# A change to a kernel

A Trainium2 kernel in Tile. Each change is traced through the code before it is run; then its result is given, and at the end why.

## The inputs

From the reference program:

~~~python
D_MODEL = 1024
BATCH = 1
SEQ = 256
DEPTH = 1
GRID_W = 64
CTX_LEN = 256
ATTN_WIDTH = 512
N_HEADS = 8
N_KV_HEADS = 2
HEAD_DIM = ATTN_WIDTH // N_HEADS
KV_REP = N_HEADS // N_KV_HEADS
KV_WIDTH = N_KV_HEADS * HEAD_DIM
CONV_WIDTH = D_MODEL - ATTN_WIDTH
CONV_HEADS = 8
CONV_K = 3
MIX_WIDTH = ATTN_WIDTH + CONV_WIDTH
IN_COLS = ATTN_WIDTH + 2 * KV_WIDTH + 3 * CONV_WIDTH
ROPE_THETA = 10000.0
ROPE_AXIS_DIM = HEAD_DIM // 2
ROPE_FREQS = ROPE_AXIS_DIM // 2
Q_BLOCK = 128
N_GROUPS = 4
EXPERTS_PER_GROUP = 8
N_EXPERTS = N_GROUPS * EXPERTS_PER_GROUP
TOP_K = 2
D_EXPERT = 768
MOE_BLOCK = 128
N_MOD = 6
EPS = 1e-6
CHUNK = 64
D_FF = 2816
FFN_RES_WEIGHT = 0.5
ADA_SUBLAYERS = 3
ADA_WIDTH = ADA_SUBLAYERS * 3 * D_MODEL
MLA_HEADS = 8
MLA_Q_RANK = 256
MLA_KV_RANK = 128
MLA_NOPE = 64
MLA_ROPE = 32
MLA_V = 64
CA_HEADS = 8
CA_HEAD_DIM = 64
CA_LEFT_CHUNKS = 8
CA_BAND = CA_LEFT_CHUNKS + 1
MAX_REL_DIST = 256
CA_WIDTH = CA_HEADS * CA_HEAD_DIM
NEG_INF = -1e30
def setup_inputs(seed=0):
    out = dict(first_inputs(seed))
    for name, value in second_inputs(seed + 1).items():
        if name != "x":
            out[name + "_2"] = value
    return out
def setup_inputs(seed=0):
    import zlib
    import numpy as np
    out = dict(_drawn_inputs(seed))
    spreads = {}
    factors = {'norm1_g': 4.949,
     'q_norm_g': 8.0,
     'k_norm_g': 8.0,
     'attn_out_g': 6.32,
     'conv_out_g': 8.0,
     'norm2_g': 4.715,
     'final_g': 2.836,
     'mla_q_norm_2': 8.0,
     'mla_kv_norm_2': 2.829,
     'rel_bias_2': 4.384,
     'ffn2_norm_2': 3.848}
    for name, (base, spread) in spreads.items():
        noise = np.random.default_rng([zlib.crc32(name.encode()), seed]).standard_normal(out[name].shape)
        drawn = base * np.exp(spread * noise) if base else spread * noise
        out[name] = __import__('jax').numpy.asarray(drawn.astype(out[name].dtype))
    for name, factor in factors.items():
        out[name] = (out[name] * factor).astype(out[name].dtype)
    return out
~~~

## The kernel

This version passes the check below. Parts that the changes do not touch are left out, as marked.

~~~python
import math
from contextlib import ExitStack
import numpy as np
import concourse.bass as bass
import concourse.tile as tile
from concourse import mybir
from concourse.bass import ds
from concourse._compat import with_exitstack
F32 = mybir.dt.float32
F32R = mybir.dt.float32r
I32 = mybir.dt.int32
AF = mybir.ActivationFunctionType
OP = mybir.AluOpType
AX = mybir.AxisListType
PSUM = bass.MemoryType.PSUM
DRAM = bass.MemoryType.DRAM
P = 128
D = 1024
KD = D // P
T = 256
EPS = 1e-6
NEG = -1e30
THETA = 10000.0
SCRATCH = 1024
_COLS = {}
def _const_table():
    parts = []
    def add(name, a):
        a = np.asarray(a, np.float32)
        _COLS[name] = (sum(p.shape[1] for p in parts), a.shape[1])
        parts.append(a)
# ... lines 32 to 50 left out
    return np.concatenate(parts, axis=1).astype(np.float32), n_keep
CONST, N_KEEP = _const_table()
_VEC = {}
def _layout(inputs):
    parts = []
    def add(name, *vs):
        a = np.concatenate([np.reshape(v, (-1, P)) for v in vs], axis=0).T
        _VEC[name] = (sum(p.shape[1] for p in parts), a.shape[1])
        parts.append(a)
    I = inputs
# ... lines 61 to 79 left out
    wgr = np.concatenate([I["w_group"][0], I["w_router"][0]], axis=1)
    wgr = np.reshape(wgr, (KD, P, 36)).transpose(1, 0, 2)
# ... lines 82 to 89 left out
def tile_kernel(ctx: ExitStack, tc: tile.TileContext, A: dict, out: bass.AP, dbg=None):
    nc = tc.nc
    SB = dict(reuse_waits="tile")
    def dump(name, t):
        if dbg and name in dbg:
            nc.sync.dma_start(dbg[name], t)
    psum = {}
    def cut(**tags):
        if psum:
            psum["stack"].close()
        psum.clear()
        psum["stack"] = ExitStack()
        ctx.push(psum["stack"].__exit__)
        psum["pool"] = psum["stack"].enter_context(
            tc.tile_pool(name="psum_" + "_".join(tags), bufs=1, space=PSUM, **SB))
        psum["tags"] = tags
    def bank(tag, name):
        return psum["pool"].tile([P, 512], F32, tag=tag, bufs=psum["tags"][tag], name=name)
    def acc_bank(name="acc"):
        return bank("acc", name)
    def mm_bank(name="mm"):
        return bank("mm", name)
    def tp_bank(name="tp"):
        return bank("tp", name)
    cut(mm=6, tp=2)
    def split(hi, lo, src, eng=None):
        nc.scalar.copy(hi, src)
        (eng or nc.vector).tensor_tensor(lo, src, hi.bitcast(F32), op=OP.subtract)
    def mm3(o, sh, sl, mh, ml, start, stop):
        nc.tensor.matmul(o, sh, mh, start=start, stop=False)
        nc.tensor.matmul(o, sh, ml, start=False, stop=False)
        nc.tensor.matmul(o, sl, mh, start=False, stop=stop)
    keep = ctx.enter_context(tc.tile_pool(name="keep", bufs=1))
    small = ctx.enter_context(tc.tile_pool(name="small", bufs=2))
    K = keep.tile([P, N_KEEP], F32, name="K")
    nc.scalar.dma_start(K, A["konst"][:, 0:N_KEEP])
    def kc(name):
        o, n = _COLS[name]
        return K[:, o:o + n]
    ident = kc("ident")
    NV = sum(n for _, n in _VEC.values())
    VEC = keep.tile([P, NV], F32, name="VEC")
    nc.sync.dma_start(VEC, A["vec"])
    def gcol(name):
        o, n = _VEC[name]
        return VEC[:, o:o + n]
    eps = keep.tile([P, 1], F32, name="eps")
    nc.vector.memset(eps, EPS)
    ones = keep.tile([P, P], F32, name="ones")
    nc.gpsimd.memset(ones, 1.0)
    S24 = keep.tile([P, 24], F32, name="S24")
    nc.scalar.activation(S24, VEC[:, 0:24], AF.Silu)
    sc1_, sc2_ = S24[:, 0:8], S24[:, 16:24]
    X = keep.tile([P, 2, D], F32, name="X")
    mods = keep.tile([P, 6, KD], F32, name="mods")
    wides = {}
    def open_wide():
        wides["stack"] = ExitStack()
        ctx.push(wides["stack"].__exit__)
        wides["pool"] = wides["stack"].enter_context(tc.tile_pool(name="wide", bufs=1, **SB))
    def wide(shape, tag, name=None):
        return wides["pool"].tile(shape, F32, tag=tag, bufs=dict(tmp=2, dg=4, full=2, sq=4)[tag], name=name or tag)
    def load_part(pool, W, part):
        raws = []
        for q in range(2):
            raw = pool.tile([P, 4, D], F32, tag="raw", name="raw")
            nc.sync.dma_start(raw, W[q * 512:(q + 1) * 512, part * D:(part + 1) * D]
                              .rearrange("(k p) n -> p k n", p=P))
            raws.append(raw)
        return raws
    def gemv(*args):
        for R in gemv_steps(*args):
            pass
        return R
    def gemv_steps(raws, sT, bias=None, R=None):
        ps = mm_bank("gv")
        if R is None:
            R = wide([P, 512], "tmp", "R")
# ... lines 168 to 180 left out
    def all_sums(acc):
        ps = mm_bank("gv")
        R = wide([P, 512], "tmp", "R")
        for j in range(4):
            nc.tensor.matmul(ps[32 * j:32 * j + 32, :256], ones[:, 0:32], acc[:, 256 * j:256 * j + 256],
                             start=True, stop=True, tile_position=(0, 32 * j))
        nc.scalar.copy(R[:, 0:256], ps[:, :256])
        return R
    def gemv_cols(R):
        tp = tp_bank()
        for half in range(2):
            nc.tensor.transpose(tp[:, half * P:(half + 1) * P], R[:, half * P:(half + 1) * P], ident)
        return tp[:, 0:256].rearrange("p (h m) -> p h m", h=2)
    def jh(c):
        return c.rearrange("p (j h) -> p h j", h=2)
    def gemv_mod(R, dst, b, g=None, col=0):
        nc.vector.tensor_tensor(jh(dst), gemv_cols(R)[:, :, col:col + 97:32], jh(b), op=OP.add)
        if g is not None:
            nc.vector.scalar_tensor_tensor(dst, dst, 1.0, g, op0=OP.add, op1=OP.mult)
    def gemv_modp(R, dst, b, g=None):
        R, m = R[:, 0:256], R[:, 256:512]
        qk = lambda a: a.rearrange("p (q k) -> p q k", k=KD)
        nc.vector.tensor_tensor(qk(m), qk(R), ka("dsel")[:, :, None].to_broadcast([P, 32, KD]), op=OP.mult)
        nc.vector.tensor_reduce(dst, m.rearrange("p (q k) -> p k q", k=KD), axis=AX.X, op=OP.add)
        nc.vector.tensor_tensor(dst, dst, b, op=OP.add)
        if g is not None:
            nc.vector.scalar_tensor_tensor(dst, dst, 1.0, g, op0=OP.add, op1=OP.mult)
    def row_sums(*args):
        for k in row_sums_steps(*args):
            pass
    def row_sums_steps(raws, s, acc, brow=None):
        nc.scalar.activation(acc, raws[0][:, 0], AF.Copy, scale=s[:, 0:1])
        if brow is not None:
            r, row = brow
            nc.vector.tensor_tensor(acc[r:r + 1], acc[r:r + 1], row, op=OP.add)
        for k in range(1, KD):
            nc.vector.scalar_tensor_tensor(acc, raws[k // 4][:, k % 4], s[:, k:k + 1], acc, op0=OP.mult, op1=OP.add)
            yield k
    def sum_cols(acc, dst, b, g=None):
        gemv_mod(all_sums(acc), dst, b, g)
    def sum_bcast(acc):
        for n in sum_bcast_steps(acc):
            pass
    def sum_bcast_steps(acc):
        for n in range(2):
            ns = slice(512 * n, 512 * n + 512)
            ps = mm_bank("bc")
            nc.tensor.matmul(ps, ones, acc[:, ns], start=True, stop=True)
            nc.scalar.copy(acc[:, ns], ps)
            yield n
    def keep_warm(n, src, bank=acc_bank):
        ps = bank("warm")
        for i in range(n):
            nc.tensor.matmul(ps[:, 0:src.shape[-1]], ident, src, start=True, stop=True)
    dry = small.tile([P, 1], F32, name="dry", bufs=1)
    junk = small.tile([P, 512], mybir.dt.bfloat16, name="junk", bufs=1)
    def sumsq(dst, src):
        nc.scalar.activation(junk[:, 0:src.shape[-1]], src, AF.Square, accum_out=dst)
    def diag(r):
        dg = wide([P, P], "dg")
        nc.vector.tensor_scalar(dg, ident, r, None, op0=OP.mult)
        return dg
    def row_rstd(x, r=None):
        s2 = small.tile([P, 2], F32, tag="s2", bufs=4, name="s2")
        if r is None:
            r = small.tile([P, 1], F32, tag="rs", bufs=4, name="rs")
        sumsq(s2[:, 0:1], x[:, 0:512])
        nc.vector.tensor_scalar(s2[:, 0:1], s2[:, 0:1], 1.0 / D, EPS, op0=OP.mult, op1=OP.add)
        sumsq(s2[:, 1:2], x[:, 512:1024])
        nc.scalar.activation(r, s2[:, 1:2], AF.Sqrt, bias=s2[:, 0:1], scale=1.0 / D)
        nc.vector.reciprocal(r, r)
        return r
    def scale_split(hi, lo, src, sc, sh, pool_lo=False):
        full = wide([P, T], "full")
        nc.scalar.activation(hi, src, AF.Identity, bias=sh, scale=sc)
        nc.vector.tensor_scalar(full, src, sc, sh, op0=OP.mult, op1=OP.add)
        (nc.gpsimd if pool_lo else nc.vector).tensor_tensor(lo, full, hi.bitcast(F32), op=OP.subtract)
    def norm_banks(*tags):
        return [bank(tag, "xT") for tag in tags]
    def norm_T(banks, x, t, n, s2=None):
        if s2 is not None:
            sumsq(s2[:, t, n:n + 1], x[:, t, 512 * n:512 * n + 512])
        for k in range(4 * n, 4 * n + 4):
            o = (k % 2) * T + t * P
            nc.tensor.transpose(banks[k // 2][:, o:o + P], x[:, t, k * P:(k + 1) * P], ident)
    def rstd(r, s2, t):
        nc.vector.tensor_scalar(s2[:, t, 0:1], s2[:, t, 0:1], 1.0 / D, EPS, op0=OP.mult, op1=OP.add)
        nc.scalar.activation(r, s2[:, t, 1:2], AF.Sqrt, bias=s2[:, t, 0:1], scale=1.0 / D)
    def norm_rows(rb, r, t):
        nc.vector.reciprocal(r, r)
        nc.tensor.matmul(rb[:, t * P:(t + 1) * P], ones, diag(r), start=True, stop=True)
    def norm_out(banks, rb, scol, bcol, hi, lo):
        rbs = wide([P, T], "sq", "rbs")
        nc.scalar.copy(rbs, rb[:, 0:T])
        fulls = []
        for k in range(KD + 1):
# ... lines 277 to 287 left out
    g_keep = ctx.enter_context(tc.tile_pool(name="g_keep", bufs=1, **SB))
    GT2 = g_keep.tile([P, D], F32, name="GT2")
    GS2 = g_keep.tile([P, D], F32, name="GS2")
    SH2 = g_keep.tile([P, D], F32, name="SH2")
    G1 = g_keep.tile([P, D], F32, name="G1")
    R5 = GT2[:, 768:1024]
    gs2p = g_keep.tile([P, KD], F32, name="gs2p")
    sh2p = g_keep.tile([P, KD], F32, name="sh2p")
    rs = g_keep.tile([P, 2], F32, name="rs")
    open_wide()
    st_ak = ExitStack()
    ak = st_ak.enter_context(tc.tile_pool(name="ak", bufs=1, **SB))
    wgr = ak.tile([P, KD, 36], F32, name="wgr")
    Lc = ak.tile([P, 36], F32, name="Lc")
    def ka(name):
        o, n = _COLS[name]
        return KA[:, o - N_KEEP:o - N_KEEP + n]
    GT1 = G1
    hc = [ak.tile([P, KD, T], F32R, name=n) for n in ("hch", "hcl")]
    mhi, mlo = hc
    qs_ = ak.tile([P, 8, T], F32R, name="qs_")
    C = ak.tile([P, 2, D], F32, name="C")
    KA = ak.tile([P, CONST.shape[1] - N_KEEP], F32, name="KA")
    oT = C[:, 0].rearrange("p (i t) -> p i t", i=4)
    cv = C[:, 1].rearrange("p (i t) -> p i t", i=4)
# ... lines 313 to 316 left out
    rq = ak.tile([P, 2, 4, 2], F32, name="rq")
    st_ring = ExitStack()
    ring = st_ring.enter_context(tc.tile_pool(name="ringA", bufs=5, side="right", **SB))
    st_a1 = ExitStack()
    a1 = st_a1.enter_context(tc.tile_pool(name="a1", bufs=1, **SB))
    nc.sync.dma_start(C, A["ctx"][0].rearrange("(t p) d -> p t d", p=P))
    nc.sync.dma_start(X, A["x"][0].rearrange("(t p) d -> p t d", p=P))
    nc.scalar.dma_start(KA, A["konst"][:, N_KEEP:])
    nc.scalar.dma_start(wgr, A["wgr"])
    Wm, Bm = A["w_mod"][0], A["b_mod"]
    Wa, Ba = A["w_ada_2"][0], A["b_ada_2"]
    BR = ak.tile([P, D], F32, name="BR")
    def brow(j):
        return 32 * j, BR[32 * j:32 * j + 1]
    parts = {i: load_part(ring, Wm, i) for i in range(2)}
    nc.scalar.dma_start(BR[0:97:32, :], Bm[0, 2 * D:6 * D].rearrange("(j n) -> j n", j=4))
    sT1, sT2 = (ak.tile([P, KD, 32], F32, name=f"sT{i}") for i in (1, 2))
    nc.vector.tensor_copy(sT2, sc2_[:, :, None].to_broadcast([P, KD, 32]))
    for i in range(2):
        nc.vector.tensor_copy(sT1[:, :, 16 * i:16 * i + 16], S24[:, 8 * i:8 * i + 8, None].to_broadcast([P, 8, 16]))
    big = a1.tile([P, 16, T], F32, name="big")
    xT = big.rearrange("p (k s) t -> p k s t", s=2)
    for s_, src in ((0, C), (1, X)):
        dg = [diag(row_rstd(src[:, t])) for t in range(2)]
        for k in range(0, KD, 2):
            ps = mm_bank("xT")
            for kk in range(2):
                for t in range(2):
                    nc.tensor.matmul(ps[:, kk * T + t * P:kk * T + (t + 1) * P],
                                     src[:, t, (k + kk) * P:(k + kk + 1) * P], dg[t], start=True, stop=True)
            nc.scalar.copy(xT[:, k:k + 2, s_], ps.rearrange("p (k t) -> p k t", k=2))
    cols = a1.tile([P, 2, 2, KD], F32, name="cols")
    for part in range(2):
        R = gemv(parts.pop(part), sT1)
        v = gemv_cols(R)
        keep_warm((28, 14)[part], R[:, 0:P], mm_bank)
        for i in range(2):
            dst = cols[:, part, i]
            nc.vector.tensor_tensor(jh(dst), v[:, :, 16 * i:16 * i + 97:32], jh(gcol(f"b_mod{part}")), op=OP.add)
            if part:
                nc.vector.scalar_tensor_tensor(dst, dst, 1.0, gcol("norm1_g"), op0=OP.add, op1=OP.mult)
    nc.vector.tensor_copy(sT1[:, :, 16:32], sT1[:, :, 0:16])
    Win = A["w_in"][0]
    gates = [big[:, 4 * i:4 * i + 4] for i in range(3)]
    kv_raw = big[:, 12:16].rearrange("p (a b) t -> p a b t", a=2)
    def load_cols(c0, n, W=Win, pool=None):
        raw = (pool or ring).tile([P, KD, n], F32, tag="raw", name="raw")
        nc.sync.dma_start(raw, W[:, c0:c0 + n].rearrange("(k p) n -> p k n", p=P))
        return raw
    def proj_tile(pool, src, h, o, eng=None):
        wh = pool.tile([P, KD, P], F32R, tag="wh", bufs=2, name="wh")
        wl = pool.tile([P, KD, P], F32R, tag="wl", bufs=2, name="wl")
        if len(src.shape) == 4:
            v = lambda w: w.rearrange("p k (two d) -> p k two d", two=2)
        else:
            v = lambda w: w
        split(v(wh), v(wl), src, eng)
        for hh, oo in zip(h, o):
            for k in range(KD):
                mm3(oo, wh[:, k], wl[:, k], hh[0][:, k], hh[1][:, k], k == 0, k == KD - 1)
    def head_stats(tiles, pool):
        ps = mm_bank("hs")
        for i, sq in enumerate(tiles):
            nc.tensor.matmul(ps[32 * i:32 * i + 32, :T], ka("ind"), sq, start=True, stop=True,
                             tile_position=(0, 32 * i))
        return ps
    def head_rinv(ps, n):
        nc.scalar.activation(rinv[0:32 * n], ps[0:32 * n, :T], AF.Sqrt, bias=eps[0:32 * n])
        nc.vector.reciprocal(rinv[0:32 * n], rinv[0:32 * n])
    def head_bcast(i, n):
        ps = mm_bank("hb")
        nc.tensor.matmul(ps[:, :T], ka(f"bsel{i}")[0:32 * n], rinv[0:32 * n], start=True, stop=True)
        return ps[:, :T]
    def square(src, eng=None):
        sq = wide([P, T], "sq")
        if eng is None:
            nc.scalar.activation(sq, src, AF.Square)
        else:
            eng.tensor_tensor(sq, src, src, op=OP.mult)
        return sq
    def rope(dst, src, cos, sin, pool):
        ps = mm_bank("sw")
        nc.tensor.matmul(ps[:, :T], kc("perm"), src, start=True, stop=True)
        t1 = pool.tile([P, T], F32, tag="rp1", bufs=2, name="rp1")
        t2 = pool.tile([P, T], F32, tag="rp2", bufs=2, name="rp2")
        nc.gpsimd.tensor_tensor(t1, src, cos, op=OP.mult)
        nc.vector.tensor_tensor(t2, ps[:, :T], sin, op=OP.mult)
        nc.gpsimd.tensor_tensor(dst, t1, t2, op=OP.add)
    rawkv = load_cols(512, 256)
    raw_q = load_cols(0, 512)
    hx = [a1.tile([P, KD, T], F32R, name=n) for n in ("hxh", "hxl")]
    for i, h in ((1, hc), (0, hx)):
        for k in range(KD):
            scale_split(h[0][:, k], h[1][:, k], xT[:, k, 1 - i], cols[:, 1, i, k:k + 1], cols[:, 0, i, k:k + 1],
                        k % 3 == 2)
    parts[2] = load_part(ring, Wm, 2)
    for s_ in range(2):
        ps = mm_bank("kv")
        proj_tile(a1, rawkv[:, :, s_ * P:(s_ + 1) * P], [hc, hx], [ps[:, 0:T], ps[:, T:2 * T]], nc.gpsimd)
        nc.scalar.copy(kv_raw[:, s_], ps.rearrange("p (a t) -> p a t", a=2))
    raw_g = {1: load_cols(1280, 512)}
    qg = ak.tile([P, 1], F32, name="qg")
    nc.vector.tensor_scalar(qg, gcol("q_norm_g"), 0.125, None, op0=OP.mult)
    sqs = []
    def q_tile(i):
        ps = mm_bank("q")
        proj_tile(a1, raw_q.rearrange("p k (two i d) -> p k i two d", two=2, i=4)[:, :, i], [hx], [ps[:, 0:T]])
        sqs.append(square(ps[:, :T]))
        qn = a1.tile([P, T], F32, tag="qn", bufs=2, name="qn")
        nc.scalar.activation(qn, ps[:, :T], AF.Copy, scale=qg)
        return qn
    def q_stack(i, src):
        for half in range(2):
            nat, oth = slice(64 * half, 64 * half + 64), slice(64 - 64 * half, 128 - 64 * half)
            nc.scalar.copy(qs_[nat, 4 * half + i], src[nat])
            nc.vector.tensor_tensor(qs_[oth, 4 * half + i], src[nat], qs_[nat, 4 * half + i].bitcast(F32),
                                    op=OP.subtract)
    def q_rope(i):
        rope(qns[i], qns[i], ka("cos1"), ka("sin1"), a1)
        q_stack(i, qns[i])
    def k_stack(c, src):
        cs = slice(c * T, (c + 1) * T)
        for half in range(2):
            nat, oth = slice(64 * half, 64 * half + 64), slice(64 - 64 * half, 128 - 64 * half)
            nc.scalar.copy(khh[nat, half, cs], src[nat])
            nc.scalar.copy(khh[oth, half, cs], src[nat])
            nc.vector.tensor_tensor(klz[nat, half, cs], src[nat], khh[nat, half, cs].bitcast(F32), op=OP.subtract)
    for half in range(2):
        oth = slice(64 - 64 * half, 128 - 64 * half)
        nc.vector.tensor_scalar(klz[oth, half], ones[oth, 0:1].to_broadcast([64, 512]), 0.0, None, op0=OP.mult)
    qns = [q_tile(0)]
    ps = head_stats([square(kv_raw[:, 0, a], nc.gpsimd) for a in range(2)], a1)
    head_rinv(ps, 2)
    qns.append(q_tile(1))
    q_rope(0)
    kg = gcol("k_norm_g")
    kn0 = a1.tile([P, T], F32, tag="kn", bufs=1, name="kn0")
    nc.vector.scalar_tensor_tensor(kn0, kv_raw[:, 0, 0], kg, head_bcast(0, 2), op0=OP.mult, op1=OP.mult)
    k_stack(0, kn0)
    kn = a1.tile([P, T], F32, tag="kn", bufs=1, name="kn")
    nc.vector.scalar_tensor_tensor(kn, kv_raw[:, 0, 1], kg, head_bcast(1, 2), op0=OP.mult, op1=OP.mult)
    qns.append(q_tile(2))
    q_rope(1)
    rope(kn, kn, ka("cos1"), ka("sin1"), a1)
    k_stack(1, kn)
    qns.append(q_tile(3))
    row_sums(parts.pop(2), sc1_, GT1, brow(0))
    q_rope(2)
    tp = tp_bank()
    for src in range(2):
        for t in range(2):
            a = 2 * src + t
            nc.tensor.transpose(tp[:, a * P:(a + 1) * P], kv_raw[:, 1, src, t * P:(t + 1) * P], ident)
    nc.vector.tensor_copy(vtok, tp.rearrange("p (a d) -> p a d", a=4))
    raw_g[2] = load_cols(1792, 512)
    parts[3] = load_part(ring, Wm, 3)
    cw = gcol("conv_w")
    for g in (1, 2, 0):
        raw = raw_g.pop(g)
        for i in range(4):
            if g == 1 and i == 1:
# ... lines 478 to 490 left out
            else:
                nc.scalar.copy(gates[g][:, i], ps[:, :T])
        if g == 1:
            raw_g[0] = load_cols(768, 512)
            R3 = gemv(parts.pop(3), sT1)
            sh2c = ak.tile([P, KD], F32, name="sh2c")
            gemv_mod(R3, sh2c, gcol("b_mod3"))
            gemv_modp(R3, sh2p, gcol("b_mod3p"))
            ps = head_stats(sqs, a1)
            qs = a1.tile([P, T], F32, tag="kn", bufs=1, name="qs")
            nc.vector.tensor_copy(qs, ps[:, :T])
            tp = tp_bank()
            for t in range(2):
                nc.tensor.transpose(tp[:, t * P:(t + 1) * P], qs[:, t * P:(t + 1) * P], ident)
            for t in range(2):
                nc.scalar.activation(rq[:, t], tp[:, t * P:(t + 1) * P].rearrange("p (i m) -> p i m", i=4)[:, :, 0:2],
                                     AF.Sqrt, bias=eps)
            nc.vector.reciprocal(rq, rq)
        elif g == 2:
            parts[4] = load_part(ring, Wm, 4)
    st_a1.close()
    st_ao = ExitStack()
    ao = st_ao.enter_context(tc.tile_pool(name="ao", bufs=1, **SB))
    st_ao2 = ExitStack()
    ao2 = st_ao2.enter_context(tc.tile_pool(name="ao2", bufs=1, **SB))
    wo_raw = [[pool.tile([P, 4, 512], F32, name=f"wo_raw{n}{q}") for q in (1, 0)][::-1] for n, pool in ((0, ao2), (1, ao))]
    Wo = A["w_out"][0]
    def load_wo(q, n):
        ns = slice(n * 512, (n + 1) * 512)
        w = wo_raw[n][q]
        if q:
            nc.sync.dma_start(w, Wo[512:1024, ns].rearrange("(k p) n -> p k n", p=P))
        else:
            for half in range(2):
                nc.sync.dma_start(w[64 * half:64 * half + 64],
                                  Wo[256 * half:256 * half + 256, ns].rearrange("(i p) n -> p i n", p=64))
    load_wo(1, 0)
    parts[5] = load_part(ring, Wm, 5)
    row_sums(parts.pop(4), sc1_, GS2)
    load_wo(1, 1)
    load_wo(0, 0)
    load_wo(0, 1)
    parts[6] = load_part(ring, Wa, 0)
    sh_f1 = mods[:, 0]
    sc_f1 = mods[:, 1]
    sh_mx = mods[:, 2]
    parts[7] = load_part(ring, Wa, 1)
    def merge_heads(*args):
        for i in merge_steps(*args):
            pass
    def merge_steps(src, base, g, sqs):
        head_rinv(head_stats(sqs, ao), 4)
        for i in range(4):
            m = wide([P, T], "full")
            nc.vector.scalar_tensor_tensor(m, src[:, i], gcol(g)[:, i:i + 1], head_bcast(i, 4),
                                           op0=OP.mult, op1=OP.mult)
            split(mhi[:, base + i], mlo[:, base + i], m)
            yield i
    cut(S=3, o=1, tp=2, mm=2)
    st_at = ExitStack()
    at = st_at.enter_context(tc.tile_pool(name="at", bufs=1, **SB))
    sqs, pes, PTs = [], [], []
    def scores(i, t, half):
        S = bank("S", "S")
        q = qs_[:, 4 * half + i, t * P:(t + 1) * P]
        nc.tensor.matmul(S, q, khh[:, half], start=True, stop=False)
        nc.tensor.matmul(S, q, klz[:, half], start=False, stop=True)
        r = rq[:, t, i, half:half + 1]
        nm = small.tile([P, 2], F32, tag="nm", bufs=4, name="nm")
        nc.vector.tensor_reduce(nm[:, 0:1], S, axis=AX.X, op=OP.max, negate=True)
        nc.vector.tensor_tensor(nm[:, 0:1], nm[:, 0:1], r, op=OP.mult)
        pe = at.tile([P, 512], F32, tag="pe", bufs=4, name="pe")
        nc.scalar.activation(pe, S, AF.Exp, bias=nm[:, 0:1], scale=r, accum_out=nm[:, 1:2])
# ... lines 564 to 566 left out
    def turn(i, t, half):
        if t == half == 0:
            PTs[:] = [at.tile([P, 4, T], F32, tag="PT", bufs=4, name="PT") for half in range(2)]
        pe, tb = pes.pop(0), tp_bank("pT")
        for kt in range(4):
            nc.tensor.transpose(tb[:, kt * P:(kt + 1) * P], pe[:, kt * P:(kt + 1) * P], ident)
        nc.scalar.copy(PTs[half][:, :, t * P:(t + 1) * P], tb.rearrange("p (k q) -> p k q", k=4))
        if t == half == 1:
            o = bank("o", "o")
            for kt in range(4):
                for half in range(2):
# ... lines 578 to 580 left out
            sqs.append(square(oT[:, i]))
    oc = _COLS["cos1"][0] - N_KEEP
    ws = KA[:, oc:oc + KD * 36].rearrange("p (k n) -> p k n", k=KD)
    gs2c = ak.tile([P, KD], F32, name="gs2c")
    R7 = wide([P, 512], "tmp", "R")
    cv_sq = [square(cv[:, i], nc.gpsimd) for i in range(4)]
    def meanwhile():
        yield from merge_steps(cv, 4, "conv_out_g", cv_sq)
        yield from sum_bcast_steps(GT1)
        nc.vector.tensor_tensor(ws, wgr, sh2c[:, :, None].to_broadcast([P, KD, 36]), op=OP.mult)
        R4 = all_sums(GS2)
        gemv_mod(R4, gs2c, gcol("b_mod4"), gcol("norm2_g"))
        gemv_modp(R4, gs2p, gcol("b_mod4p"), gcol("norm2_gp"))
        nc.vector.tensor_tensor(wgr, wgr, gs2c[:, :, None].to_broadcast([P, KD, 36]), op=OP.mult)
        yield
        rows = row_sums_steps(parts.pop(6), sc2_, SH2)
        for k in gemv_steps(parts.pop(5), sT1, brow(3), R5):
            if k is not None:
                next(rows, None)
            yield
        ps = mm_bank("lc")
        for k in range(KD):
            nc.tensor.matmul(ps[:, 0:36], ones, ws[:, k], start=(k == 0), stop=(k == KD - 1))
        nc.vector.tensor_copy(Lc, ps[:, 0:36])
        yield from gemv_steps(parts.pop(7), sT2, None, R7)
        gemv_mod(R7, sc_f1, gcol("b_ada1"), gcol("ffn1_norm_2"))
        sum_cols(SH2, sh_f1, gcol("b_ada0"))
    more = meanwhile()
# ... lines 609 to 616 left out
    for a in more:
        pass
    st_ring.close()
    dump("oT", oT)
    merge_heads(oT, 0, "attn_out_g", sqs)
    st_at.close()
    cut(S=2, o=1, tp=2, mm=1, acc=2)
    def add_acc(t, n, acc, gate, scale=1.0, eng=nc.vector):
        ns = slice(n * 512, (n + 1) * 512)
        tmp = wide([P, 512], "tmp")
        nc.vector.scalar_tensor_tensor(tmp, acc, scale, gate[:, ns], op0=OP.mult, op1=OP.mult)
        eng.tensor_tensor(X[:, t, ns], X[:, t, ns], tmp, op=OP.add)
    xT2 = C.rearrange("p a (k t) -> p (a k) t", t=T)
    s2 = small.tile([P, 2, 2], F32, name="s2r", bufs=1)
    Lp = []
    def logits(n):
        if n == 0:
            Lp.extend((mm_bank("Lp"), bank("o", "Lp")))
        for t in range(2):
            sumsq(s2[:, n, t:t + 1], X[:, t, 512 * n:512 * n + 512])
        for t in range(2):
            ps = bank("S", "xT2")
            for kk in range(4):
                k = 4 * n + kk
                nc.tensor.transpose(ps[:, kk * P:(kk + 1) * P], X[:, t, k * P:(k + 1) * P], ident)
            for i, copy in enumerate((nc.scalar.copy, nc.vector.tensor_copy)):
                copy(xT2[:, 4 * n + 2 * i:4 * n + 2 * i + 2, t * P:(t + 1) * P],
                     ps[:, 2 * i * P:2 * i * P + 2 * P].rearrange("p (k t) -> p k t", k=2))
    def logits_mm(n):
        for t in range(2):
            for k in range(4 * n, 4 * n + 4):
                nc.tensor.matmul(Lp[t][:, 0:36], xT2[:, k, t * P:(t + 1) * P], wgr[:, k],
                                 start=(k == 0), stop=(k == KD - 1))
    order = [4, 5, 6, 7, 0, 1, 2, 3]
    for n in range(2):
        ns = slice(n * 512, (n + 1) * 512)
        accs = [acc_bank(f"wo{t}") for t in range(2)]
        ws = []
        for a, k in enumerate(order):
            i = 4 * (a % 2)
            wh, wl = (qs_[:, i + b:i + b + 2].rearrange("p a t -> p (a t)") for b in (0, 2))
            split(wh, wl, wo_raw[n][k // 4][:, k % 4])
            ws.append((a, k, wh, wl))
            if a != 6:
                for t in range(2):
                    ts = slice(t * P, (t + 1) * P)
                    for b, kk, wh, wl in ws:
                        mm3(accs[t], mhi[:, kk, ts], mlo[:, kk, ts], wh, wl, b == 0, b == 7)
                ws = []
            if n == 1 and a == 2:
# ... lines 667 to 670 left out
        for t in range(2):
            add_acc(t, n, accs[t], GT1)
        if n == 0:
            st_ao2.close()
    logits(1)
    V = nc.vector
# ... lines 677 to 680 left out
    L = small.tile([P, 2, 36], F32, name="L", bufs=1)
# ... lines 682 to 688 left out
    ORDER = (4,3,2,5,6,1,0,7,8,9,11,10,13,12)
    epools = [st_e.enter_context(tc.tile_pool(name=f"e{i}", bufs=1, side="right", **SB)) for i in range(len(ORDER))]
# ... lines 691 to 693 left out
    def load_piece():
        e, i = divmod(n_e[0], 6)
        if e < 32:
            W, n = Ws[i // 2]
            n //= 2
            w = epools[ORDER[n_e[0] % len(ORDER)]].tile([P, n, 3072 // n], F32, tag="ew", name="ew")
            n_e[0] += 1
            v = W[e].rearrange("(p k) n -> p k n", p=P)[:, n * (i % 2):n * (i % 2) + n]
            cuts = (0, 2, 3) if e == 31 and i == 5 else (0, n)
            for a, b in zip(cuts, cuts[1:]):
                nc.sync.dma_start(w[:, a:b], v[:, a:b])
            pieces.append(w)
    with tc.manual_schedule(engines={mybir.EngineType.SP}):
        for i in range(len(ORDER)):
            load_piece()
    tabs = ctx.enter_context(tc.tile_pool(name="tabs", bufs=1, **SB))
    B = tabs.tile([P, 8, T], F32, name="B")
    COS = tabs.tile([P, T], F32, name="COS")
    SIN = tabs.tile([P, T], F32, name="SIN")
    m_keep = st_e.enter_context(tc.tile_pool(name="m_keep", bufs=1, **SB))
    slot = m_keep.tile([P, 2, 32], F32, name="slot")
    Wt = m_keep.tile([P, 2, 32], F32, name="Wt")
    iota = m_keep.tile([P, 32], F32, name="iota")
    nc.gpsimd.iota(iota, pattern=[[1, 32]], base=-1000, channel_multiplier=0, allow_small_or_imprecise_dtypes=True)
    nblk = m_keep.tile([P, 1], I32, name="nblk")
    cut(acc=4, mm=3, tp=1)
    me = st_e.enter_context(tc.tile_pool(name="me", bufs=2, **SB))
    flat, n_st = B.rearrange("p h t -> p (h t)"), [0]
    def st(n):
        n_st[0] += 2 * n
        return flat[:, n_st[0] - 2 * n:n_st[0]].rearrange("p (t n) -> p t n", t=2)
    def ge(a):
        return a.rearrange("p t (g e) -> p t g e", g=4)
# ... lines 727 to 752 left out
    rk = mm_bank("rk")
    nc.tensor.matmul(rk[:, 0:32], kc("tri"), A12[:, 0], start=True, stop=True)
    nc.tensor.matmul(rk[:, 32:64], kc("tri"), A12[:, 1], start=True, stop=False)
    nc.tensor.matmul(rk[:, 32:64], ones, A12[:, 0], start=False, stop=True)
    V.scalar_tensor_tensor(slot, A12, -1000.0, rk[:, 0:64].rearrange("p (t e) -> p t e", t=2), op0=OP.mult, op1=OP.add)
# ... lines 758 to 780 left out
    FG = SH2
# ... lines 782 to 784 left out
    def prep(g):
        oh = me.tile([P, 2, 4, 32], F32, name="oh")
        ohr = me.tile([P, 2, 4, 32], F32, name="ohr", bufs=1)
# ... lines 788 to 791 left out
        xg = me.tile([P, KD, P], F32, name="xg", bufs=1)
# ... lines 793 to 802 left out
    def back(g, oh):
        nc.gpsimd.tensor_tensor(oh, oh, Wt[:, :, 4 * g:4 * g + 4, None].to_broadcast([P, 2, 4, 32]), op=OP.mult)
        ws = me.tile([P, T], F32, name="ws")
        tp = tp_bank()
        for t in range(2):
            nc.tensor.transpose(tp[:, t * P:(t + 1) * P], oh[:, t].rearrange("p a s -> p (a s)"), ident)
        nc.vector.tensor_copy(ws, tp[:, :T])
        return ws
    def load_bias():
        rb = A["rel"]
        nc.sync.dma_start(B, bass.AP(tensor=rb.tensor, offset=rb.offset, ap=[[1, P], [512, 8], [1, T]]))
    def turn_bias():
        for h in range(0, 8, 2):
            ps = mm_bank("bw")
            nc.tensor.matmul(ps, kc("anti"), B[:, h:h + 2].rearrange("p h t -> p (h t)"), start=True, stop=True)
            nc.vector.tensor_copy(B[:, h:h + 2], ps.rearrange("p (h t) -> p h t", h=2))
        nc.vector.tensor_tensor(B[:, :, 192:256], B[:, :, 192:256],
                                kc("mask")[:, None, :].to_broadcast([P, 8, 64]), op=OP.add)
    def angles():
        V = nc.vector
# ... lines 823 to 842 left out
    def load_fg():
        nc.sync.dma_start(FG, A["final_g"][None, :].to_broadcast([P, D]))
# ... lines 845 to 848 left out
    for g in range(8):
        xg, oh = nxt
        ya = yas[g % 2]
        for a in range(4):
# ... lines 853 to 855 left out
            work = me.tile([P, 192], F32, name="sg"), *(me.tile([P, 6, 32], F32, name=n) for n in ("h", "hT"))
# ... lines 857 to 880 left out
    r1 = tabs.tile([P, 2], F32, name="r1")
    tail(ctx, tc, nc, A, out, dump, dict(
        X=X, small=small, kc=kc, ident=ident, gcol=gcol, sc2_=sc2_, row_sums=row_sums, sum_cols=sum_cols, sum_bcast=sum_bcast, B=B, COS=COS, SIN=SIN,
        load_part=load_part, ones=ones, row_rstd=row_rstd, norm_T=norm_T, norm_banks=norm_banks, norm_rows=norm_rows, norm_out=norm_out, rstd=rstd, sumsq=sumsq, rope=rope, mm3=mm3, split=split, mm_bank=mm_bank,
        tp_bank=tp_bank, acc_bank=acc_bank, eps=eps, load_cols=load_cols, SB=SB, diag=diag, macc=macc, dry=dry, keep_warm=keep_warm, FG=FG, wide=wide, r1=r1,
        sh_f1=sh_f1, sc_f1=sc_f1, square=square, mods=mods, G1=G1, GT2=GT2, GS2=GS2, SH2=SH2, add_acc=add_acc, cut=cut, bank=bank))
def expert(nc, work, mm_bank, xg, wg, wu, wd, dsts, gain):
# ... lines 888 to 902 left out
        row = wd(b)
# ... lines 904 to 906 left out
    for j in range(4):
        nc.vector.tensor_tensor(dsts[j], y[32 * j:32 * j + 32, 0:256],
                                gain[32 * j:32 * j + 32], op=OP.mult)
def overflow(tc, nc, places, nblk, A, Xp, rs, gs2p, sh2p, slot, Wt, iota, ident, macc, gain, mm_bank, tp_bank):
    Wg, Wu, Wd = A["w_gate"][0], A["w_up"][0], A["w_down"][0]
    w0, w1, B, COS, SIN = places
# ... lines 913 to 943 left out
                def rows(W, w):
                    v = W[ds(e, 1)].rearrange("e (p k) n -> p (e k) n", p=P)
                    def load(k):
                        piece = (w0, w1)[k % 2][:, 0:w]
                        nc.sync.dma_start(piece, v[:, k, :])
                        return piece
                    return load
# ... lines 951 to 956 left out
def tail(ctx, tc, nc, A, out, dump, H):
# ... lines 958 to 962 left out
    mm_bank, tp_bank, acc_bank, load_cols = (H[n] for n in ("mm_bank", "tp_bank", "acc_bank", "load_cols"))
    cut, bank = H["cut"], H["bank"]
    V = nc.vector
    t0 = ctx.enter_context(tc.tile_pool(name="t0", bufs=1, side="right", **SB))
    hh = t0.tile([P, KD, T], F32R, name="hh")
    hl = t0.tile([P, KD, T], F32R, name="hl")
    oA = [t0.tile([P, 4, T], F32R, name=n) for n in ("oAh", "oAl")]
    mods, G1, G2 = H["mods"], H["G1"], H["GT2"]
    ring = ctx.enter_context(tc.tile_pool(name="ringT", bufs=3, side="right", **SB))
    Wa, Ba = A["w_ada_2"][0], A["b_ada_2"]
    sc2_ = H["sc2_"]
    load_part, row_sums, sum_cols, sum_bcast = (H[n] for n in ("load_part", "row_sums", "sum_cols", "sum_bcast"))
    def ada(plan, pool):
        pieces = []
        todo = [(p[1], k) for p in plan for k in range(KD)]
        def load():
            if todo:
                part, k = todo.pop(0)
                piece = pool.tile([P, D], F32, tag="ap", bufs=3, name="ap")
                nc.sync.dma_start(piece, Wa[k * P:(k + 1) * P, part * D:(part + 1) * D])
                pieces.append(piece)
# ... lines 984 to 1003 left out
    def load_up(Wi, c):
        raw = ring.tile([P, KD, 2, 256], F32, tag="raw", name="raw")
        for s in range(2):
            c0 = s * 2816 + c * 256
            nc.sync.dma_start(raw[:, :, s], Wi[:, c0:c0 + 256].rearrange("(k p) n -> p k n", p=P))
        return raw
    def gate_up(w):
        pg = mm_bank("pg")
        for s in range(2):
            for k in range(KD):
                mm3(pg[:, s * T:(s + 1) * T], w[s][0][:, k], w[s][1][:, k], hh[:, k], hl[:, k], k == 0, k == KD - 1)
        return pg
    def ffn(Wi, Wo, gate, plan, rate, then, first=None, pre=None, last=None):
        with tc.tile_pool(name="ffn", bufs=2, side="right", **SB) as fp:
# ... lines 1018 to 1021 left out
            first_of = {n: fp.tile(sh, dt, tag=n, name=n) for n, (sh, dt) in places.items()}
            def ftile(n):
                return first_of.pop(n, None) or fp.tile(places[n][0], places[n][1], tag=n, name=n)
            def load(c, raw=None):
                raw = raw or load_up(Wi, c)
                rd = ftile("rawd")
                nc.sync.dma_start(rd, Wo[c * 256:(c + 1) * 256, :].rearrange("(f p) n -> p f n", p=P))
                raws[c] = raw, rd
            def wtile():
                return ftile("wh"), ftile("wl")
            def split_up(w, c, f, s, eng=None):
                split(w[0][:, :, s], w[1][:, :, s], raws[c][0][:, :, s, f * P:(f + 1) * P], eng)
            ahead_of = {}
            def up_w(c, f):
                if f == 0:
                    load(c)
                wt = ahead_of[c, f] = wtile()
                for s in range(2):
                    split_up(wt, c, f, s)
# ... lines 1041 to 1059 left out
            def down_w(c, f):
                dh, dl = ftile("dh"), ftile("dl")
                split(dh, dl, raws[c][1][:, f])
                return dh, dl
            def down(c, f, gh, gl, dh, dl, t, n):
                ts, ns = slice(t * P, (t + 1) * P), slice(n * 512, (n + 1) * 512)
                mm3(accs[t][n], gh[:, ts], gl[:, ts], dh[:, ns], dl[:, ns],
                    c == 0 and f == 0, c == 10 and f == 1)
# ... lines 1068 to 1080 left out
            def ending():
                ws.extend(down_w(*d) for d in ((10, 0), (10, 1)))
                if last is not None:
                    more.append(last(wtile))
                    next(more[0])
# ... lines 1086 to 1119 left out
    rt = small.tile([P, 2], F32, name="rt", bufs=1)
    s2 = small.tile([P, 2, 2], F32, name="s2t", bufs=1)
    sa = small.tile([P, 2, 2], F32, name="sa", bufs=1)
    CHAIN = {mybir.EngineType.Activation, mybir.EngineType.DVE}
    nb = {}
    def closing():
        for t in range(2):
            V.tensor_scalar(X[:, t], X[:, t], r1[:, t:t + 1], None, op0=OP.mult)
    def ahead(t, n, tags=("mm", "mm", "mm", "tp"), rb="acc"):
        i = nb["i"] = nb.get("i", -1) + 1
        if i == 0:
# ... lines 1131 to 1143 left out
    def mixed(scol, bcol):
        norm_out(nb["banks"], nb["rb"], scol, bcol, hh, hl)
    W = A["w_in_2"][0]
# ... lines 1147 to 1174 left out
        def start(t, n):
            ns = slice(n * 512, (n + 1) * 512)
            V.tensor_tensor(X[:, t, ns], macc[t][n], FG[:, ns], op=OP.mult)
            sumsq(sa[:, t, n:n + 1], macc[t][n])
            norm_T(banks, X, t, n)
        def sq_v(t):
            sq = wide([P, 512], "tmp")
            V.scalar_tensor_tensor(sq, X[:, t, 512:1024], 1.0, X[:, t, 512:1024], op0=OP.mult, op1=OP.mult,
                                   accum_out=s2[:, t, 1:2])
        def sums(t):
            a, b = sa[:, t, 0:1], sa[:, t, 1:2]
            V.tensor_tensor(a, a, b, op=OP.add)
            V.tensor_scalar(b, a, EPS / D, EPS * EPS, op0=OP.mult, op1=OP.add)
            V.scalar_tensor_tensor(b, s2[:, t, 1:2], 1.0 / D, b, op0=OP.mult, op1=OP.add)
            nc.scalar.activation(rt[:, t:t + 1], s2[:, t, 0:1], AF.Sqrt, bias=b, scale=1.0 / D)
# ... lines 1190 to 1211 left out
    cut(acc=3, mm=2, po=1, tp=2)
    st_mp = ExitStack()
    mp = st_mp.enter_context(tc.tile_pool(name="mix", bufs=1, **SB))
    oB = [mp.tile([P, 4, T], F32R, name=n) for n in ("oBh", "oBl")]
    cq = mp.tile([P, 4, T], F32, name="cq")
    ck = mp.tile([P, 4, T], F32, name="ck")
    sga = mp.tile([P, KD, T], F32, name="sga")
    vA, vB = (H[n].rearrange("p (t n) -> p t n", t=2) for n in ("GS2", "SH2"))
    def wpair(shape=(KD, P)):
        return [mp.tile([P] + list(shape), F32R, tag=t, bufs=3, name=t) for t in ("wh", "wl")]
    def project(raw, c, dst, M=P):
        for i in range(M // P):
            wh, wl = wpair()
            split(wh, wl, raw[:, :, c + i * P:c + (i + 1) * P])
            for k in range(KD):
                mm3(dst[:, i * T:(i + 1) * T], wh[:, k], wl[:, k], hh[:, k], hl[:, k], k == 0, k == KD - 1)
    def halves(ps):
        return ps.rearrange("p (a t) -> p a t", a=2)
# ... lines 1230 to 1238 left out
        ps = [acc_bank("cv") for t in range(2)]
# ... lines 1240 to 1262 left out
    def fill(n=1):
        for i in range(n):
            next(fills, None)
    st_ml = ExitStack()
    ml = st_ml.enter_context(tc.tile_pool(name="mla", bufs=1, **SB))
    lat = ml.tile([P, 3, T], F32, name="lat")
    kpr = ml.tile([P, T], F32, name="kpr")
# ... lines 1270 to 1273 left out
    raw = ring.tile([P, 2560], F32, tag="raw", name="raw")
# ... lines 1275 to 1280 left out
    lin = ml.tile([P, T], F32, tag="rp1", bufs=2, name="lin")
    rql = ml.tile([P, 2], F32, name="rql")
    kr = kpr
    rope(kr, kpr, COS, SIN, ml)
    ps = mm_bank("lm")
# ... lines 1286 to 1300 left out
    q96 = ml.tile([96, 8, T], F32, name="q96")
    k96 = ml.tile([96, 8, T], F32, name="k96")
    for i in range(2):
        ps = acc_bank("qp")
# ... lines 1305 to 1308 left out
        qp = ml.tile([P, T], F32, tag="qp", bufs=2, name="qp")
# ... lines 1310 to 1315 left out
        ps = acc_bank("qn")
# ... lines 1317 to 1329 left out
        ps = acc_bank("va")
        nc.tensor.matmul(ps, lat[:, 2, t * P:(t + 1) * P], ukv[:, :, 64:128], start=True, stop=True)
        nc.scalar.copy(vA[:, t], ps)
    SEG = ((0, slice(0, P)), (1, slice(P, P + T)))
    def weigh(i, score, bias, scale=None):
        pes = []
        for a in range(2):
            h = 2 * i + a
            S = mm_bank("S")
# ... lines 1339 to 1341 left out
            pe = mp.tile([P, 384], F32, tag="pe", bufs=4, name="pe")
            src = bias(pe, S, h)
            m3 = small.tile([P, 4], F32, tag="m3", bufs=4, name="m3")
# ... lines 1345 to 1357 left out
    def attend(i, pes, v, o):
        PTs = []
        for pe in pes:
# ... lines 1361 to 1363 left out
            PT = mp.tile([P, 384], F32, tag="PT", bufs=2, name="PT")
# ... lines 1365 to 1379 left out
    def bias_a(pe, S, h):
        for c in (64, 320):
            V.tensor_tensor(S[:, c:c + 64], S[:, c:c + 64], mask, op=OP.add)
        return S[:, 0:384]
    def bias_b(pe, S, h):
        V.tensor_tensor(pe[:, 0:P], S[:, 0:P], B[:, h, P:T], op=OP.add)
        V.tensor_tensor(pe[:, P:384], S[:, P:384], B[:, h], op=OP.add)
        return pe
    def score_a(h):
        return q96[:, h], k96[:, h]
    def score_b(h):
        hp = slice(64 * (h % 2), 64 * (h % 2) + 64)
        return cq[hp, h // 2], ck[hp, h // 2]
    def heads(weights, v, o):
        pes = weights(0)
        fill()
        for i in range(1, 4):
            nxt = weights(i)
            attend(i - 1, pes, v, o)
            pes = nxt
            fill()
        attend(3, pes, v, o)
# ... lines 1402 to 1404 left out
    mo = st_mo.enter_context(tc.tile_pool(name="mixo", bufs=1, **SB))
    sg[1] = mo.tile([P, KD, T], F32, name="sgb")
# ... lines 1407 to 1409 left out
    for br, (Wb, o) in enumerate(((A["w_branch_a_2"][0], oA), (A["w_branch_b_2"][0], oB))):
        raw = ring.tile([P, 4, D], F32, tag="raw", name="raw")
# ... lines 1412 to 1426 left out
    for n in range(2):
        raw = ring.tile([P, KD, 512], F32, tag="raw", name="raw")
# ... lines 1429 to 1431 left out
    for n in range(2):
        accs = [acc_bank(f"wo{t}") for t in range(2)]
# ... lines 1434 to 1441 left out
        if n == 1:
            for s in range(2):
                pre[1].append([mo.tile([P, KD, P], F32R, tag=t, bufs=2, name=t) for t in ("ph", "pl")])
# ... lines 1445 to 1453 left out
    cut(acc=4, mm=3, tp=1)
# ... lines 1455 to 1459 left out
    def close(t, n):
        ns = slice(512 * n, 512 * n + 512)
        sumsq(s2[:, t, n:n + 1], X[:, t, ns])
        if t == 1:
            rstd(rt[:, n:n + 1], s2, n)
            if n == 0:
                nc.gpsimd.tensor_tensor(X[:, t, ns], X[:, t, ns], fg[:, ns], op=OP.mult)
        if t + n == 2:
            for i in range(2):
                r = rt[:, i:i + 1]
                V.reciprocal(r, r)
                for m in (1, 0):
                    ms = slice(512 * m, 512 * m + 512)
                    if i == 1 and m == 0:
                        nc.scalar.activation(X[:, i, ms], X[:, i, ms], AF.Copy, scale=r)
                    else:
                        V.scalar_tensor_tensor(X[:, i, ms], X[:, i, ms], r, fg[:, ms], op0=OP.mult, op1=OP.mult)
                    nc.sync.dma_start(out[0, i * P:(i + 1) * P, ms], X[:, i, ms])
# ... lines 1478 to 1480 left out
_INS = ['x', 'ctx', 'w_mod', 'b_mod', 'w_in', 'w_out', 'norm2_g', 'w_gate', 'w_up', 'w_down', 'final_g', 'positions_2',
        'w_ada_2', 'b_ada_2', 'ffn1_w_in_2', 'ffn1_w_out_2', 'w_in_2', 'mla_w_uq_2', 'mla_w_ukv_2',
        'w_branch_a_2', 'w_branch_b_2', 'w_out_2', 'ffn2_w_in_2', 'ffn2_w_out_2', 'final_norm_2']
_OUTS = [((1, 256, 1024), 'float32')]
def kernel(**inputs):
# ... lines 1486 to 1495 left out
    for name, a in named:
        arrays[f"in_{name}_dram"] = a
        args[name] = nc.dram_tensor(f"in_{name}_dram", a.shape, _mybir.dt.from_np(a.dtype),
                                    kind="ExternalInput").ap()
    shape, dtype = _OUTS[0]
    out = nc.dram_tensor("out_0_dram", shape, _mybir.dt.from_np(_np.dtype(dtype)), kind="ExternalOutput").ap()
# ... lines 1502 to 1506 left out
~~~

## The check

Each version is built for the chip and then run in the instruction-level simulator with its race detector on. The run must end, and the outputs must be finite and agree with the reference within bounds. A version can fail by a data race, a semaphore race, a deadlock, NaN or inf, wrong values, a read of memory that it has not written, or a refusal by the build. The simulator fills memory that was never written with NaN and refuses most reads of bytes that still belong to an earlier tile. Tile gives a tile its slot at its first write; tiles of one tag take their slots in the order in which the code first writes them, while other ready work may be reordered; a deadlock over slots is found when the kernel is built. The race detector takes semaphore waits and drains, with what follows from them, as order. Queue order serves between TensorE's matmuls and transposes, except in the row-tile case below; on another engine it does not order a compute instruction's write after an earlier compute instruction's read, whatever the distance. It also counts as data races, when nothing orders them, two engines on one PSUM bank and 32-partition quadrant, reads included; two matmuls from different row tiles of one tiling mode into one bank and quadrant; and two Pool instructions in which different Q7 cores both read or both write the same 16 partitions, the cores being counted from each operand's start partition. A wait on an engine's compute instruction covers its earlier compute instructions. Most reads of SBUF or PSUM bytes last written under another tensor's name are refused, padding included.

## Change 1, to the kernel above

~~~diff
--- before.py
+++ after.py
@@ -303,6 +303,7 @@
         o, n = _COLS[name]
         return KA[:, o - N_KEEP:o - N_KEEP + n]
     GT1 = G1
+    R2 = GT1[:, 768:1024]
     hc = [ak.tile([P, KD, T], F32R, name=n) for n in ("hch", "hcl")]
     mhi, mlo = hc
     qs_ = ak.tile([P, 8, T], F32R, name="qs_")
@@ -321,15 +322,12 @@
     a1 = st_a1.enter_context(tc.tile_pool(name="a1", bufs=1, **SB))
     nc.sync.dma_start(C, A["ctx"][0].rearrange("(t p) d -> p t d", p=P))
     nc.sync.dma_start(X, A["x"][0].rearrange("(t p) d -> p t d", p=P))
-    nc.scalar.dma_start(KA, A["konst"][:, N_KEEP:])
-    nc.scalar.dma_start(wgr, A["wgr"])
     Wm, Bm = A["w_mod"][0], A["b_mod"]
     Wa, Ba = A["w_ada_2"][0], A["b_ada_2"]
     BR = ak.tile([P, D], F32, name="BR")
     def brow(j):
         return 32 * j, BR[32 * j:32 * j + 1]
     parts = {i: load_part(ring, Wm, i) for i in range(2)}
-    nc.scalar.dma_start(BR[0:97:32, :], Bm[0, 2 * D:6 * D].rearrange("(j n) -> j n", j=4))
     sT1, sT2 = (ak.tile([P, KD, 32], F32, name=f"sT{i}") for i in (1, 2))
     nc.vector.tensor_copy(sT2, sc2_[:, :, None].to_broadcast([P, KD, 32]))
     for i in range(2):
@@ -404,6 +402,9 @@
         nc.gpsimd.tensor_tensor(dst, t1, t2, op=OP.add)
     rawkv = load_cols(512, 256)
     raw_q = load_cols(0, 512)
+    nc.sync.dma_start(KA, A["konst"][:, N_KEEP:])
+    nc.sync.dma_start(wgr, A["wgr"])
+    nc.sync.dma_start(BR[0:97:32, :], Bm[0, 2 * D:6 * D].rearrange("(j n) -> j n", j=4))
     hx = [a1.tile([P, KD, T], F32R, name=n) for n in ("hxh", "hxl")]
     for i, h in ((1, hc), (0, hx)):
         for k in range(KD):
@@ -448,6 +449,7 @@
     ps = head_stats([square(kv_raw[:, 0, a], nc.gpsimd) for a in range(2)], a1)
     head_rinv(ps, 2)
     qns.append(q_tile(1))
+    gemv(parts.pop(2), sT1, brow(0), R2)
     q_rope(0)
     kg = gcol("k_norm_g")
     kn0 = a1.tile([P, T], F32, tag="kn", bufs=1, name="kn0")
@@ -460,7 +462,6 @@
     rope(kn, kn, ka("cos1"), ka("sin1"), a1)
     k_stack(1, kn)
     qns.append(q_tile(3))
-    row_sums(parts.pop(2), sc1_, GT1, brow(0))
     q_rope(2)
     tp = tp_bank()
     for src in range(2):
@@ -586,7 +587,14 @@
     cv_sq = [square(cv[:, i], nc.gpsimd) for i in range(4)]
     def meanwhile():
         yield from merge_steps(cv, 4, "conv_out_g", cv_sq)
-        yield from sum_bcast_steps(GT1)
+        for n in range(2):
+            ps = mm_bank("g1")
+            for i in range(2):
+                j = 2 * n + i
+                nc.tensor.matmul(ps[:, 256 * i:256 * i + 256], ka(f"bsel{j}")[32 * j:32 * j + 32],
+                                 R2[32 * j:32 * j + 32], start=True, stop=True, tile_position=(32 * j, 0))
+            nc.scalar.copy(GT1[:, 512 * n:512 * n + 512], ps)
+            yield
         nc.vector.tensor_tensor(ws, wgr, sh2c[:, :, None].to_broadcast([P, KD, 36]), op=OP.mult)
         R4 = all_sums(GS2)
         gemv_mod(R4, gs2c, gcol("b_mod4"), gcol("norm2_g"))
@@ -620,7 +628,6 @@
     dump("oT", oT)
     merge_heads(oT, 0, "attn_out_g", sqs)
     st_at.close()
-    cut(S=2, o=1, tp=2, mm=1, acc=2)
     def add_acc(t, n, acc, gate, scale=1.0, eng=nc.vector):
         ns = slice(n * 512, (n + 1) * 512)
         tmp = wide([P, 512], "tmp")
@@ -635,7 +642,7 @@
         for t in range(2):
             sumsq(s2[:, n, t:t + 1], X[:, t, 512 * n:512 * n + 512])
         for t in range(2):
-            ps = bank("S", "xT2")
+            ps = tp_bank("xT2")
             for kk in range(4):
                 k = 4 * n + kk
                 nc.tensor.transpose(ps[:, kk * P:(kk + 1) * P], X[:, t, k * P:(k + 1) * P], ident)
@@ -650,7 +657,7 @@
     order = [4, 5, 6, 7, 0, 1, 2, 3]
     for n in range(2):
         ns = slice(n * 512, (n + 1) * 512)
-        accs = [acc_bank(f"wo{t}") for t in range(2)]
+        accs = [bank("S", f"wo{t}") for t in range(2)]
         ws = []
         for a, k in enumerate(order):
             i = 4 * (a % 2)
~~~

### Trace

1. The diff, hunk by hunk.
- Hunk 1 adds `R2 = GT1[:, 768:1024]`, a [128, 256] view of tile `G1`.
- Hunk 2 removes the ScalarE-queue loads of `KA`, `wgr` and `BR`.
- Hunk 3 issues the same three loads on `nc.sync`, after `raw_q = load_cols(0, 512)`.
- Hunk 4 adds `gemv(parts.pop(2), sT1, brow(0), R2)` after `q_tile(1)`: one "mm" bank, two "raw" slots read, `R2` written.
- Hunk 5 removes `row_sums(parts.pop(2), sc1_, GT1, brow(0))`.
- Hunk 6 replaces `sum_bcast_steps(GT1)` by four matmuls with `tile_position=(32 * j, 0)`, two per "mm" bank, and one ScalarE copy per bank into `GT1`.
- Hunk 7 removes `cut(S=2, o=1, tp=2, mm=1, acc=2)`; `cut(S=3, o=1, tp=2, mm=2)` stays in force.
- Hunk 8 moves the `xT2` transposes from tag "S" to tag "tp".
- Hunk 9 moves `accs` from tag "acc" to tag "S".

2. Moved loads. Is any of the three tiles read before its new load line? The first printed `ka(...)` calls that run are `ka("ind")` in `head_stats` and `ka("cos1")` in `q_rope(0)`, both after `q_tile(0)`. `wgr` is first read in `meanwhile`. The two early calls `gemv(parts.pop(part), sT1)` pass no bias, so `brow` is first used in hunk 4. All of these follow the new lines in program order, and Tile makes each reader wait for the DMA. Source and tile are both F32, so no cast is needed on the SP queue. The three tiles have their own names in `ak` with one slot each, so the SP queue does not block on them.

3. The new gemv. `parts[2] = load_part(ring, Wm, 2)` stands before the kv projection, so `parts.pop(2)` finds it. With 5 "raw" slots, the allocations run: parts 0 and 1 (four slots), `rawkv` (fifth), `raw_q` (freed by part 0), part 2 (two slots freed by parts 0 and 1), `raw_g[1]` (the last slot of part 1). Live at the gemv: at most `rawkv`, `raw_q`, two of part 2 and `raw_g[1]`, which is 5. The gemv releases part 2 earlier than `row_sums` did, so no slot cycle is added. `sT1` has had columns 16:32 overwritten with 0:16 by then, so all 32 columns hold `sc1_`. `brow(0)` is partition 0 of `BR`, written by `BR[0:97:32, :]`. The body of `gemv_steps` after `R = wide(...)` is left out; how it applies the bias and fills `R` is not settled by the printed lines.

4. Who writes `G1` before it is read? `row_sums` wrote all 1024 columns. Now the gemv writes 768:1024, the copy of trip n=0 writes 0:512 and that of n=1 writes 512:1024. `add_acc(t, n, accs[t], GT1)` comes after `for a in more: pass`, so both halves are written by then. The n=1 copy overwrites `R2`; it reads `ps`, which matmuls j=2 and j=3 produce from `R2`, and matmuls j=0 and j=1 are earlier on TensorE, whose matmuls complete in program order. The overwrite follows all four reads.

5. The four new matmuls by hand.
- n=0, i=0: j=0, stationary `bsel0[0:32]`, moving `R2[0:32]`, tile (0, 0), output `ps[:, 0:256]`.
- n=0, i=1: j=1, `bsel1[32:64]`, `R2[32:64]`, tile (32, 0), output `ps[:, 256:512]` of the same `ps`.
- n=1, i=0: j=2, partitions 64:96, tile (64, 0), new `ps`, columns 0:256.
- n=1, i=1: j=3, partitions 96:128, tile (96, 0), same `ps`, columns 256:512.

The row positions match the operands' start partitions, and the column position 0 matches the output start. `bsel0` to `bsel3` are already used by `head_bcast(i, 4)` as [128, 128] stationaries, so a 32-partition slice gives K=32, M=128, N=256. Each output is 1024 bytes per partition inside one 2 KiB bank. Both matmuls carry `start=True, stop=True`; the second clears the written-bits of the bank but not the data, and nothing accumulates afterwards, so the flags do no harm.

6. Are two row tiles allowed into one bank? `ps = mm_bank("g1")` is `[P, 512]` F32, exactly one bank. Matmuls j=0 and j=1 both write partitions 0:128 of it, all four quadrants, in the same 32-row tiling mode, from row tiles 0 and 32. The Trainium skill, "PSUM — Partial Sum Buffer", states that different row tiles cannot access one bank at the same time, that software has to synchronise them, and that two such writes into one bank and quadrant raised the collision error when measured; disjoint columns do not separate them. The Trainium skill, "TensorE: Matmul & The Clock Gate", states that matmuls on different row groups start about 4 ns apart and run concurrently, so N=256 streams overlap almost entirely. What stands between the two? They are adjacent in the `for i in range(2)` loop, with no `yield`, wait or drain. Their columns 0:256 and 256:512 share no bytes, and their inputs share no write. Tile gives two TensorE instructions on one tile queue order only, and the check does not accept queue order across row tiles of one tiling mode in one bank and quadrant. Could j=1 wait on something that follows from j=0? Its inputs `KA` and `R2` were complete long before, and its bank is the one j=0 already holds. The only reader of j=0's output is the copy, which comes after j=1. The pair is unordered, and j=2 with j=3 repeats it in the next bank. The tiled matmuls of `all_sums` and `head_stats` use `(0, 32 * j)`, column tiles on separate quadrants, which is a different case.

7. Values, briefly. `head_bcast` uses `bsel{i}` to spread per-head values over partitions; the new code needs its slice to fill all 128 partitions. The lines of `_const_table` that build `bsel` are left out, so whether the product is the wanted broadcast cannot be formed. Any error there would show only at the output comparison.

8. The removed `cut`. It closed the PSUM pool and opened a new one; slot reuse now runs through the tags of the old pool, which Tile tracks per tile. Banks: 3 + 1 + 2 + 2 = 8. `accs` takes 2 of 3 "S" slots; at n=1 the second tile needs a slot of n=0, freed by `add_acc`, which precedes it in program order. `logits` takes 2 "tp" slots per call, each freed by its copies. `Lp` holds one "mm" and the one "o" slot, which `turn` has released. With `acc_bank` no longer a tag here, a call to it in the left-out lines between 667 and 693 would fail; the printed ones have no such call before `cut(acc=4, mm=3, tp=1)`.

9. The two `xT2` copies, ScalarE and VectorE on one bank, now read a "tp" tile of the same `[P, 512]` shape; Tile serialises two engines on one bank within a tile. SBUF use does not grow, since `R2` is a view.

10. Weighing. Steps 2, 3, 4, 8 and 9 close on printed lines. Step 6 finds a fault present on every schedule: row tiles 0 and 32 writing one bank with queue order alone, met in `meanwhile` during the first attention. The doubt on `bsel` in step 7 is only possible and would surface later. The forecast is a data race reported as a PSUM bank conflict on the first "g1" bank.

Verdict before the run: it fails with a data race (chance of passing: 5 in 100).

### Result

The version failed with a data race.

~~~text
PsumBankConflict: PSUM bank conflict (core 0): PE WRITE(g1_1359) and the earlier PE WRITE(g1_1359) both use PSUM bank 4, partitions 0-31, and nothing orders them: the earlier instruction is PE instruction #740 and engine PE is only synchronized with PE instructions through #727. PSUM collision: two Tensor Engine matmuls from different row tiles (stationary operands at SBUF partitions 0 and 32, tiling mode 32x128) write the same PSUM bank quadrant (partitions 0-127 and 0-127) without ordering. The PE array runs different row tiles of one tiling mode concurrently; on trn2 this is NRT error 1004 (PSUM_COLLISION) at 4 or more fp32 columns per matmul and silently wrong sums at 1-2 columns.
Prior Instruction I-1360 :  PE Matmult wait:S[DVE_49]>=143 out=[dt.float32@g1_1359_set:[[512, 128], [1, 256]]] in=[dt.float32@G1_84_set+768:[[1024, 32], [1, 256]], dt.float32@KA_100_set+32:[[1088, 32], [1, 128]]] start_tensor_calc=True stop_tensor_calc=True tile_size=(32, 128) tile_position=(0, 0) 
Current Instruction I-1361 :  PE Matmult out=[dt.float32@g1_1359_set+256:[[512, 128], [1, 256]]] in=[dt.float32@G1_84_set+33536:[[1024, 32], [1, 256]], dt.float32@KA_100_set+34976:[[1088, 32], [1, 128]]] start_tensor_calc=True stop_tensor_calc=True tile_size=(32, 128) tile_position=(32, 0)  update:S[PE_49]+=6
~~~

## Trying a fix

Step 6 found this: instructions I-1360 and I-1361 are j=0 and j=1, row tiles 0 and 32, both writing `g1_1359` in PSUM bank 4. The repair must put each bank's pair on one row tile; contracting all 128 partitions does so without more banks.

~~~diff
--- before.py
+++ after.py
@@ -592,6 +592,5 @@
             for i in range(2):
                 j = 2 * n + i
-                nc.tensor.matmul(ps[:, 256 * i:256 * i + 256], ka(f"bsel{j}")[32 * j:32 * j + 32],
-                                 R2[32 * j:32 * j + 32], start=True, stop=True, tile_position=(32 * j, 0))
+                nc.tensor.matmul(ps[:, 256 * i:256 * i + 256], ka(f"bsel{j}"), R2, start=True, stop=True)
             nc.scalar.copy(GT1[:, 512 * n:512 * n + 512], ps)
             yield
~~~

With all 128 rows contracted, queue order serves between the two writes. `head_bcast(i, 4)` already uses the full `bsel{i}` against nonzero `rinv` rows, so its rows outside group i must be zero, and the sum is unchanged if all of `R2` is finite. No bank is added. The remaining risks are the left-out bias handling in `gemv_steps` and a race hidden behind this stop in the new PSUM tags; both look small, since the build succeeded. Chance of passing: 85 in 100.

The patched version passed the check.

The run confirms that the race is gone and the values are accepted; the patched version was not run on a chip. The patch cures the fault, giving up the row-tile overlap. "The repair must put each bank's pair on one row tile" is too strong: a bank per row tile, or a wait or drain between the two, would serve too. That the build succeeded showed nothing about a race or the bias values. That `bsel{i}` is zero outside its group was inferred, as `_const_table` is left out.

## Why change 1 failed

The rule comes from the message and from the Trainium skill, "PSUM — Partial Sum Buffer": different row tiles of one tiling mode run concurrently and need ordering on one bank and quadrant, even in disjoint columns. Before the change, `sum_bcast_steps(GT1)` broadcast with full-height `ones`, one row tile per bank. A run on a chip would be harmed too: both sources give error 1004 at 4 or more fp32 columns, and these matmuls write 256 (not run on hardware).

The trace in hindsight. Step 6 decided it, with the right cause and pair (j=0, j=1). Two false phrases, neither decisive. Step 6: "their inputs share no write"; both `bsel` slices come from the one load of `KA`. Step 10: "Steps 2, 3, 4, 8 and 9 close on printed lines"; steps 2 to 4 rested on left-out `gemv_steps` (it runs twice before the moved loads, and it fills `R2`), and step 8 on left-out lines that could call `acc_bank`. The patched version keeps the moved loads, the new gemv, the removal of the `cut` and the retagged banks, so its pass settles steps 2 to 4 and 8 in the simulator. Step 7 rested on left-out `_const_table`: whole `bsel{j}` gives accepted values; values from the 32-row slice were not tested alone. The repeat at j=2, j=3 follows from the code but was not reported; the patch removes it too.

To carry over. When a change adds or moves matmuls on different row tiles, list the PSUM bank and quadrants each one writes. Two row tiles of one tiling mode on one bank and quadrant can collide even in disjoint columns unless a wait or drain, or what follows from one, orders them.
